# Two-layer network: latent and differential attention, dense feed-forward, mixture of experts

A Trainium2 kernel in Tile, and a series of changes to it. Each change is traced through the code, then its result is given.

The kernel keeps 256 tokens of width 1024 in SBUF as `self.x`, in two blocks of 128 partitions, and passes them through two layers of attention, feed-forward, gating and layer norm. Weights are streamed by DMA into raw tiles and split into a rounded part and a remainder, so that `mm3` builds each product from three TensorE matmuls that accumulate in PSUM. PSUM is shared by a pool `mm` of three slots and a pool `at` of five, which ScalarE and VectorE empty. Root-mean-square norms sum squares through the ScalarE accumulator output and take the inverse root on VectorE with an integer starting guess and three Newton steps. No semaphore is written in the printed code: Tile adds the waits, among them those for the tiles that instructions read and write and for the slots that tiles of one tag share.

## The inputs

The reference program's inputs, by name, type and shape:

~~~text
x: float32 [1, 256, 1024]
p: float32 [2, 1, 256, 256]
positions: int32 [1, 256]
rel_bias_table: float32 [32, 8]
w_in: float32 [2, 1024, 5792]
b_gate: float32 [2, 2048]
lambda_q1: float32 [2, 64]
lambda_k1: float32 [2, 64]
lambda_q2: float32 [2, 64]
lambda_k2: float32 [2, 64]
diff_subln_g: float32 [2, 128]
mla_q_norm_g: float32 [2, 384]
w_uq: float32 [2, 384, 768]
mla_kv_norm_g: float32 [2, 256]
w_ukv: float32 [2, 256, 1024]
w_branch_diff: float32 [2, 1024, 1024]
w_branch_mla: float32 [2, 512, 1024]
w_out: float32 [2, 1024, 1024]
ln_mix_g: float32 [2, 1024]
ln_mix_b: float32 [2, 1024]
dense_w1: float32 [1, 1024, 2816]
dense_w3: float32 [1, 1024, 2816]
dense_w2: float32 [1, 2816, 1024]
router_w: float32 [1, 1024, 8]
expert_w1: float32 [1, 8, 1024, 3584]
expert_w3: float32 [1, 8, 1024, 3584]
expert_w2: float32 [1, 8, 3584, 1024]
w_ple_gate: float32 [2, 1024, 1024]
w_ple_proj: float32 [2, 256, 1024]
ln_ffn_g: float32 [2, 1024]
ln_ffn_b: float32 [2, 1024]
~~~

## The kernel

This version passes the check below. Parts that the changes do not touch are left out, as marked.

~~~python
import math
import numpy as np
import concourse.bass as bass
import concourse.tile as tile
from concourse import mybir
from concourse.masks import make_identity
F32 = mybir.dt.float32
F32R = mybir.dt.float32r
BF16 = mybir.dt.bfloat16
I32 = mybir.dt.int32
U32 = mybir.dt.uint32
AF = mybir.ActivationFunctionType
OP = mybir.AluOpType
AX = mybir.AxisListType
PSUM = bass.MemoryType.PSUM
D = 1024
T = 256
DEPTH = 2
KC = D // 128
H = 8
FF = 2816
NE = 8
EF = 3584
EPS = 1e-5
ALPHA = (2.0 * DEPTH) ** 0.25
NEG = -1e30
MLA_SCALE = 96.0 ** -0.5
MAGIC = 12582912.0
C_DQ, C_DK, C_DV, C_CQ, C_G = 0, 1024, 2048, 3072, 3744
BLK = (slice(0, 128), slice(128, 384))
MM_BUFS = 3
RAW_BUFS = 4
XRAW_BUFS = 5
HL_BUFS = 4
def _pieces(x, bits, n):
    out = []
    for _ in range(n):
        m, e = math.frexp(x)
        p = math.ldexp(round(math.ldexp(m, bits)), e - bits)
        out.append(p)
        x -= p
    return out
def shape_consts():
    inv = np.power(10000.0, -(np.arange(16, dtype=np.float64) / 16.0)).astype(np.float32)
    b = np.arange(32)
    big = 2.0 ** 30
    n = np.arange(0, 4096)
    large = 16 + (np.log(np.maximum(n, 1).astype(np.float32) / np.float32(16))
                  / np.float32(math.log(8.0)) * np.float32(16)).astype(np.int32)
# ... lines 50 to 54 left out
    c[:, 0] = np.tile(lo, 4)
    c[:, 1] = np.tile(hi, 4)
    c[:, 2:18] = inv[None, :]
    return c
class Net:
    def __init__(self, tc, ins, consts, out, tap=None):
        self.tc, self.nc, self.i, self.c, self.out = tc, tc.nc, ins, consts, out
        self.rsum = {}
        self.xp, self.turn = None, 0
        self.tap = tap or (lambda name, ap: None)
    def stream(self, src, a, b):
        nc = self.nc
        if self.xp is not None and self.turn % (RAW_BUFS + XRAW_BUFS) < XRAW_BUFS:
            raw = self.xp.tile([128, 2048], F32, name="raw", tag="xraw", bufs=XRAW_BUFS)
        else:
            raw = self.wp.tile([128, 2048], F32, name="raw", tag="raw", bufs=RAW_BUFS)
# ... lines 71 to 74 left out
        for k0 in range(0, a, step):
            k1 = min(k0 + step, a)
            n = (k1 - k0) * b
            hi = self.wp.tile([128, 1024], F32R, name="whi", tag="whi", bufs=HL_BUFS)
            lo = self.wp.tile([128, 1024], F32R, name="wlo", tag="wlo", bufs=HL_BUFS)
            r = raw[:, k0 * b:k1 * b]
            nc.scalar.copy(hi[:, :n], r)
            nc.vector.tensor_tensor(lo[:, :n], r, hi[:, :n], op=OP.subtract)
            for k in range(k1 - k0):
                hv.append(hi[:, k * b:(k + 1) * b])
                lv.append(lo[:, k * b:(k + 1) * b])
        return hv, lv
    @staticmethod
    def rows(w, k0, nk, c0, ncol):
        return w[k0 * 128:(k0 + nk) * 128, c0:c0 + ncol].rearrange("(k p) n -> p k n", p=128)
    def mm3(self, ps, sh, sl, mh, ml, first, last):
        mm = self.nc.tensor.matmul
        mm(ps, sh, ml, start=first, stop=False)
        mm(ps, sh, mh, start=False, stop=False)
        mm(ps, sl, mh, start=False, stop=last)
    def split(self, hi, lo, src):
        self.nc.scalar.copy(hi, src)
        self.nc.vector.tensor_tensor(lo, src, hi, op=OP.subtract)
    def newton(self, y, v, n):
        nc = self.nc
        nc.vector.tensor_scalar(y.bitcast(I32), v.bitcast(I32), -0.5, float(0x5F3759DF), op0=OP.mult, op1=OP.add)
        t = self.sp.tile([128, 16], F32, name="nt", tag="nt", bufs=3)[:, :n]
        for _ in range(3):
            nc.vector.tensor_tensor(t, y, y, op=OP.mult)
            nc.vector.tensor_tensor(t, t, v, op=OP.mult)
            nc.vector.tensor_scalar(t, t, -0.5, 1.5, op0=OP.mult, op1=OP.add)
            nc.vector.tensor_tensor(y, y, t, op=OP.mult)
    def start(self):
        nc, cp, i = self.nc, self.cp, self.i
        self.x = cp.tile([128, 2, D], F32, name="x")
        for tb in range(2):
            nc.sync.dma_start(self.x[:, tb], i["x"][0, tb * 128:(tb + 1) * 128, :])
        self.ident = cp.tile([128, 128], F32, name="ident")
        make_identity(nc, self.ident)
        self.cst = cp.tile([128, 18], F32, name="cst")
        nc.gpsimd.dma_start(self.cst, self.c)
        vec = self.vec = cp.tile([44, 128], F32, name="vec")
        for r0, nr, nm in ((0, 32, "b_gate"), (32, 6, "mla_q_norm_g"), (38, 4, "mla_kv_norm_g"), (42, 2, "diff_subln_g")):
            nc.gpsimd.dma_start(vec[r0:r0 + nr], i[nm].rearrange("l (a p) -> (l a) p", p=128))
        self.new_xt()
        for tb in range(2):
            self.transpose_x(tb)
    def vectors(self):
        nc, cp, i = self.nc, self.cp, self.i
        pv = self.ap.tile([128, 512], F32, name="pv", tag="at")
        nc.tensor.transpose(pv[:, :44], self.vec, self.ident[:44, :44])
        self.vt = cp.tile([128, 44], F32, name="vt")
        nc.scalar.copy(self.vt, pv[:, :44])
        self.mask = cp.tile([128, 384], F32, name="mask")
        nc.gpsimd.memset(self.mask, 0.0)
        for c0 in (0, 256):
            nc.gpsimd.affine_select(out=self.mask[:, c0:c0 + 128], in_=self.mask[:, c0:c0 + 128],
                                    pattern=[[-1, 128]], compare_op=OP.is_ge, fill=NEG, base=0,
                                    channel_multiplier=1)
    def lambdas(self):
        nc, cp, i = self.nc, self.cp, self.i
        lam = self.mp.tile([128, 2, 2, 2, 64], F32, name="lam", tag="ed", bufs=2)
# ... lines 137 to 140 left out
        self.sg = cp.tile([128, 2], F32, name="sg")
        self.nlam = cp.tile([128, 2], F32, name="nlam")
        lp = self.mp.tile([128, 2, 2, 64], F32, name="lp", tag="em", bufs=2)
        ls = cp.tile([128, 2, 2], F32, name="ls")
        nc.vector.tensor_tensor(lp, lam[:, 0], lam[:, 1], op=OP.mult)
        nc.vector.tensor_reduce(ls, lp, op=OP.add, axis=AX.X)
        le = cp.tile([128, 2, 2], F32, name="le")
        nc.scalar.activation(le, ls, AF.Exp)
        nc.vector.tensor_tensor(self.nlam, le[:, 1], le[:, 0], op=OP.subtract)
        for l in range(DEPTH):
            li = 0.8 - 0.6 * math.exp(-0.3 * l)
            nc.vector.tensor_scalar(self.nlam[:, l:l + 1], self.nlam[:, l:l + 1], -li, None, op0=OP.add)
            nc.vector.tensor_scalar(self.sg[:, l:l + 1], self.vt[:, 42 + l:43 + l], 1.0 - li, None, op0=OP.mult)
    def rope_tables(self):
        nc, cp, i = self.nc, self.cp, self.i
        with self.tc.tile_pool(name="rope", reuse_waits="tile", bufs=1) as rp:
            cst = self.cst
            pi = rp.tile([128, 2], I32, name="pi")
            nc.gpsimd.dma_start(pi, i["positions"].rearrange("o (t p) -> p (o t)", p=128))
            pf = rp.tile([128, 2], F32, name="pf")
            nc.vector.tensor_copy(pf, pi)
            ang = rp.tile([128, 2, 16], F32, name="ang")
            for tb in range(2):
                nc.vector.tensor_scalar(ang[:, tb], cst[:, 2:18], pf[:, tb:tb + 1], None, op0=OP.mult)
            kk, n0, n1 = (rp.tile([128, 2, 16], F32, name=nm) for nm in ("kk", "n0", "n1"))
            def nearest(dst, src, f):
                nc.vector.tensor_scalar(dst, src, f, MAGIC, op0=OP.mult, op1=OP.add)
                nc.vector.tensor_scalar(dst, dst, -MAGIC, None, op0=OP.add)
            def add(dst, src, f):
                nc.vector.scalar_tensor_tensor(dst, src, f, dst, op0=OP.mult, op1=OP.add)
# ... lines 171 to 189 left out
            self.cs = cp.tile([128, 2, 2, 16], F32, name="cs")
# ... lines 191 to 196 left out
    def bias_start(self):
        nc, cp, i = self.nc, self.cp, self.i
        self.bias = self.bp.tile([128, H, 384], F32, name="bias")
        pos = i["positions"]
        bp = self.mp
        tb_ = bp.tile([128, 4, H], F32, name="btab", tag="bt0")
# ... lines 203 to 206 left out
        for n in range(3):
            q = bp.tile([128, 32], BF16, name=f"btp{n}")
# ... lines 209 to 214 left out
        ih_, fh_ = (bp.tile([128, 768], F32, name=nm, tag="ed", bufs=2) for nm in ("bpi", "bpf"))
        ii, ih = ih_.bitcast(I32)[:, 0:ptot], ih_.bitcast(I32)[:, 384:384 + ptot]
        fh, fl = fh_[:, 0:ptot], fh_[:, 384:384 + ptot]
        btmp = bp.tile([128, 4, 8, 128], F32, name="btmp", tag="gt")
# ... lines 219 to 232 left out
    def bias_unit(self, u):
        nc, bp, fl = self.nc, self.mp, self.bpos
        lo, hi = self.cst[:, 0:1], self.cst[:, 1:2]
        qb, ng, k0, g0 = (0, 32, 320, 8 * u) if u < 4 else (1, 64, 256, 8 * (u - 4))
        d, mx = self.btmp[:, 2 * (u % 2)], self.btmp[:, 2 * (u % 2) + 1]
        oh = bp.tile([128, 8, 128], BF16, name="bo", tag="bo", bufs=2)
# ... lines 239 to 243 left out
        ps = self.ap.tile([128, 512], F32, name="bps", tag="at")
# ... lines 245 to 250 left out
        if u in (3, 11):
            for c0 in ((0,) if u == 3 else (256,)):
                nc.gpsimd.affine_select(out=self.bias[:, :, c0:c0 + 128], in_=self.bias[:, :, c0:c0 + 128],
                                        pattern=[[0, H], [-1, 128]], compare_op=OP.is_ge, fill=NEG, base=0,
                                        channel_multiplier=1)
    def transpose_x(self, tb, cs=(0, 1)):
        nc = self.nc
        for k0 in (4 * c for c in cs):
            ps = self.ap.tile([128, 4, 128], F32, name="xps", tag="at")
            for k in range(4):
                nc.tensor.transpose(ps[:, k, :], self.x[:, tb, (k0 + k) * 128:(k0 + k + 1) * 128], self.ident)
            self.split(self.xh[:, k0:k0 + 4, tb * 128:(tb + 1) * 128],
                       self.xl[:, k0:k0 + 4, tb * 128:(tb + 1) * 128], ps)
    def new_xt(self):
        self.xh = self.tp.tile([128, KC, T], F32R, name="xh", tag="xh")
        self.xl = self.tp.tile([128, KC, T], F32R, name="xl", tag="xl")
    def load_bcast(self, pool, tag, nm, l):
        t = pool.tile([128, D], F32, name=nm, tag=tag)
        s = self.i[nm]
        self.nc.gpsimd.dma_start(t, bass.AP(tensor=s.tensor, offset=s.offset + l * D, ap=[[0, 128], [1, D]]))
        return t
    def store(self, tb, c):
        if self.out is not None:
            self.nc.sync.dma_start(self.out[0, tb * 128:(tb + 1) * 128, c * 512:(c + 1) * 512],
                                   self.x[:, tb, c * 512:(c + 1) * 512])
    def residual(self, tb, c, ps, f):
        xv = self.x[:, tb, c * 512:(c + 1) * 512]
        if c == 0:
            self.rsum[tb] = self.sp.tile([128, 2], F32, name="rsum", bufs=2)
        self.nc.vector.scalar_tensor_tensor(xv, xv, f, ps, op0=OP.mult, op1=OP.add,
                                            accum_out=self.rsum[tb][:, c:c + 1])
    def layernorm(self, tb, g, b, after=None):
        nc, sp = self.nc, self.sp
        r = self.x[:, tb]
        s = self.rsum[tb]
        nm = sp.tile([128, 1], F32, name="lnm", bufs=2)
        v = sp.tile([128, 1], F32, name="lv", bufs=2)
        y = sp.tile([128, 1], F32, name="ly", bufs=2)
        t = sp.tile([128, 1], F32, name="lt", bufs=2)
        u = self.mp.tile([128, D], F32, name="lnu", bufs=1)
        w = self.mp.tile([128, D], F32, name="lnw", bufs=1)
        nc.vector.tensor_scalar(nm, s[:, 0:1], s[:, 1:2], -1.0 / D, op0=OP.add, op1=OP.mult)
        nc.scalar.activation(w, r, AF.Square, bias=nm, accum_out=v)
        nc.vector.scalar_tensor_tensor(u, r, nm, g, op0=OP.add, op1=OP.mult)
        nc.vector.tensor_scalar(v, v, 1.0 / D, EPS, op0=OP.mult, op1=OP.add)
        nc.vector.tensor_scalar(y.bitcast(I32), v.bitcast(I32), -0.5, float(0x5F3759DF), op0=OP.mult, op1=OP.add)
        for _ in range(3):
            nc.vector.scalar_tensor_tensor(t, y, v, y, op0=OP.mult, op1=OP.mult)
            nc.vector.tensor_scalar(t, t, -0.5, 1.5, op0=OP.mult, op1=OP.add)
            nc.vector.tensor_tensor(y, y, t, op=OP.mult)
        for c in range(2):
            cs = slice(c * 512, (c + 1) * 512)
            nc.vector.scalar_tensor_tensor(r[:, cs], u[:, cs], y, b[:, cs], op0=OP.mult, op1=OP.add)
            if after:
                after(tb, c)
    def xs(self, ps, hv, lv, k0, nk, tb, ntot, lhs):
        s = slice(tb * 128, (tb + 1) * 128)
        for k in range(nk):
            kk = k0 + k
            self.mm3(ps, lhs[0][:, kk, s], lhs[1][:, kk, s], hv[k], lv[k], kk == 0, kk == ntot - 1)
    def ws(self, ps, hv, lv, a, nk, rhs):
        cs = slice(a * 128, (a + 1) * 128)
        for k in range(nk):
            self.mm3(ps, hv[k][:, cs], lv[k][:, cs], rhs[0][:, k, :], rhs[1][:, k, :], k == 0, k == nk - 1)
    def mixer(self, l):
        nc, i = self.nc, self.i
        w_in = i["w_in"][l]
        mp, sp = self.mp, self.sp
        xt = (self.xh, self.xl)
        first = l == 0
        c = mp.tile([128, 2, 672], F32, name="c", tag="c")
        ss = sp.tile([128, 2, 2], F32, name="css", bufs=1)
        cps = []
        for c0, n in ((C_CQ, 384), (C_CQ + 384, 288)):
            pss = [self.mmp.tile([128, 512], F32, name="cps", tag="mm")[:, :n] for _ in range(2)]
            for k0 in (0, 4):
                hv, lv = self.stream(self.rows(w_in, k0, 4, c0, n), 4, n)
                for tb in range(2):
                    self.xs(pss[tb], hv, lv, k0, 4, tb, KC, xt)
            cps.append(pss)
        if first:
            self.vectors()
        for j, (c0, n) in enumerate(((0, 384), (384, 288))):
            for tb in range(2):
                (nc.vector.tensor_copy if tb else nc.scalar.copy)(c[:, tb, c0:c0 + n], cps[j][tb])
        sq = mp.tile([128, 384], F32, name="csq", tag="em", bufs=2)
        for tb in range(2):
            for j, n in ((0, 384), (1, 256)):
                nc.scalar.activation(sq[:, :n], c[:, tb, 384 * j:384 * j + n], AF.Square, accum_out=ss[:, tb, j:j + 1])
                nc.vector.tensor_scalar(ss[:, tb, j:j + 1], ss[:, tb, j:j + 1], 1.0 / n, EPS, op0=OP.mult, op1=OP.add)
        rs = sp.tile([128, 4], F32, name="crs", bufs=1)
        self.newton(rs, ss.rearrange("p a b -> p (a b)"), 4)
        for tb in range(2):
            for j, n in ((0, 384), (1, 256)):
                cv = c[:, tb, 384 * j:384 * j + n]
                nc.vector.tensor_scalar(cv, cv, rs[:, 2 * tb + j:2 * tb + j + 1], None, op0=OP.mult)
        cth = mp.tile([128, 5, T], F32R, name="cth", tag="cth")
        ctl = mp.tile([128, 5, T], F32R, name="ctl", tag="ctl")
        for j in range(5):
            ps = self.ap.tile([128, T], F32, name="ctp", tag="at")
            for tb in range(2):
                nc.tensor.transpose(ps[:, tb * 128:(tb + 1) * 128], c[:, tb, j * 128:(j + 1) * 128], self.ident)
            g = self.vt[:, 32 + 3 * l + j:33 + 3 * l + j] if j < 3 else self.vt[:, 38 + 2 * l + j - 3:39 + 2 * l + j - 3]
            nc.scalar.mul(cth[:, j], ps, g)
            nc.vector.scalar_tensor_tensor(ctl[:, j], ps, g, cth[:, j], op0=OP.mult, op1=OP.subtract)
        dq = mp.tile([128, H, T], F32, name="dq", tag="dq")
        dk = mp.tile([128, H, T], F32, name="dk", tag="dk")
        def dqk(n):
            dst, c0, g = ((dq, C_DQ), (dk, C_DK))[n // 4] + (n % 4,)
            hv, lv = self.stream(self.rows(w_in, 0, KC, c0 + g * 256, 256), KC, 256)
            ps = self.mmp.tile([128, 2, T], F32, name="dqp", tag="mm")
            for a in range(2):
                self.ws(ps[:, a, :], hv, lv, a, KC, xt)
            nc.scalar.mul(dst[:, 2 * g:2 * g + 2, :], ps, 0.125 if dst is dq else 1.0)
            if first and n >= 2:
                self.bias_unit(n - 2)
# ... lines 367 to 370 left out
        qa = mp.tile([128, 2, H, 96], F32, name="qa", tag="t1")
        ka = mp.tile([128, 2, H, 96], F32, name="ka", tag="t2")
        vm = mp.tile([128, 2, H, 64], F32, name="vm", tag="vm")
        ct = (cth, ctl)
        for g in range(2):
            hv, lv = self.stream(self.rows(i["w_uq"][l], 0, 3, g * 384, 384), 3, 384)
            for tb in range(2):
                ps = self.mmp.tile([128, 512], F32, name="uqp", tag="mm")[:, :384]
# ... lines 379 to 381 left out
        for g in range(2):
            for tb in range(2):
                ps = self.mmp.tile([128, 4, 128], F32, name="ukp", tag="mm")
# ... lines 385 to 396 left out
        qt = mp.tile([96, H, T], F32, name="qt", tag="qt")
        kt = mp.tile([96, H, T], F32, name="kt", tag="kt")
        ob = mp.tile([128, 2, H, 64], F32, name="ob", tag="c")
        obh = mp.tile([128, 4, T], F32R, name="obh", tag="cth")
        obl = mp.tile([128, 4, T], F32R, name="obl", tag="ctl")
        v = mp.tile([128, 2, H, 128], F32, name="v", tag="t1")
        def dv(n):
            g, k0 = n // 2, 4 * (n % 2)
            if k0 == 0:
                self.dvp = [self.mmp.tile([128, 512], F32, name="dvp", tag="mm") for _ in range(2)]
            hv, lv = self.stream(self.rows(w_in, k0, 4, C_DV + g * 512, 512), 4, 512)
            for tb in range(2):
                self.xs(self.dvp[tb], hv, lv, k0, 4, tb, KC, xt)
                if k0:
                    nc.scalar.copy(v[:, tb, 4 * g:4 * g + 4, :].rearrange("p a b -> p (a b)"), self.dvp[tb])
            if first:
                for u in {0: (6,), 1: (7,), 2: (8, 9), 3: (10, 11)}[n]:
                    self.bias_unit(u)
        def qk(h):
            for n, (src, dst) in enumerate(((qa, qt), (ka, kt))):
                ps = self.ap.tile([96, 2, T], F32, name="qkp", tag="at")
                for hh in range(2):
                    for tb in range(2):
                        nc.tensor.transpose(ps[:, hh, tb * 128:(tb + 1) * 128], src[:, tb, h + hh, :], self.ident)
                (nc.scalar.copy if n else nc.vector.tensor_copy)(dst[:, h:h + 2, :], ps)
        qk(0)
        st = self.mla_scores(0, qt, kt)
        for h in range(H):
# ... lines 425 to 430 left out
            if h % 4 == 3:
                j0 = h // 4 * 2
                ps = self.ap.tile([128, 2, T], F32, name="obp", tag="at")
# ... lines 434 to 438 left out
            if h < 4:
                dqk(4 + h)
            else:
                dv(h - 4)
        gt = mp.tile([128, 16, T], F32, name="gt", tag="gt")
        def gates(g):
            hv, lv = self.stream(self.rows(w_in, 0, KC, C_G + g * 256, 256), KC, 256)
            ps = self.mmp.tile([128, 2, T], F32, name="gtp", tag="mm")
            for a in range(2):
                self.ws(ps[:, a, :], hv, lv, a, KC, xt)
                n = 2 * g + a
                nc.vector.tensor_scalar(gt[:, n, :], ps[:, a, :], self.vt[:, 16 * l + n:16 * l + n + 1], None, op0=OP.add)
        oa = mp.tile([128, 2, H, 128], F32, name="oa", tag="t2")
        oss = sp.tile([128, H, 2], F32, name="oss", bufs=1)
        ors = sp.tile([128, H, 2], F32, name="ors", bufs=1)
        oth = mp.tile([128, H, T], F32R, name="oth", tag="qt")
        otl = mp.tile([128, H, T], F32R, name="otl", tag="kt")
        st = self.diff_scores(l, 0, dq, dk)
        for h in range(H):
            cur = st
            if h + 1 < H:
                st = self.diff_scores(l, h + 1, dq, dk)
            self.diff_out(h, cur, v, oa, oss)
            gates((h + 4) % 8)
            if h % 4 == 3:
                h0 = h - 3
                ov = oss[:, h0:h0 + 4].rearrange("p a b -> p (a b)")
                rv = ors[:, h0:h0 + 4].rearrange("p a b -> p (a b)")
                nc.vector.tensor_scalar(ov, ov, 1.0 / 128.0, EPS, op0=OP.mult, op1=OP.add)
                self.newton(rv, ov, 8)
                for b in range(2):
                    nc.vector.tensor_tensor(oa[:, b, h0:h0 + 4, :], oa[:, b, h0:h0 + 4, :],
                                            ors[:, h0:h0 + 4, b:b + 1].to_broadcast([128, 4, 128]), op=OP.mult)
                for a in (0, 2):
                    ps = self.ap.tile([128, 2, T], F32, name="otp", tag="at")
                    for hh in range(2):
                        for tb in range(2):
                            nc.tensor.transpose(ps[:, hh, tb * 128:(tb + 1) * 128], oa[:, tb, h0 + a + hh, :], self.ident)
                    hs = slice(h0 + a, h0 + a + 2)
                    nc.scalar.mul(oth[:, hs], ps, self.sg[:, l:l + 1])
                    nc.vector.scalar_tensor_tensor(otl[:, hs], ps, self.sg[:, l:l + 1], oth[:, hs], op0=OP.mult, op1=OP.subtract)
        self.tap(f"ob{l}", ob)
        self.tap(f"oa{l}", oa)
        for a in (2, 3, 0, 1):
            nc.scalar.activation(gt[:, 4 * a:4 * a + 4], gt[:, 4 * a:4 * a + 4], AF.Sigmoid)
        for g in range(2):
            hv, lv = self.stream(self.rows(i["w_branch_mla"][l], 0, 4, g * 512, 512), 4, 512)
            for a in (0, 2):
                n = 8 + 4 * g + a
                ps = self.mmp.tile([128, 2, T], F32, name="bbp", tag="mm")
# ... lines 489 to 491 left out
        mh = mp.tile([128, KC, T], F32R, name="mh", tag="dq")
        ml = mp.tile([128, KC, T], F32R, name="ml", tag="dk")
        def branch(g):
            hv, lv = self.stream(self.rows(i["w_branch_diff"][l], 0, KC, g * 256, 256), KC, 256)
            ps = self.mmp.tile([128, 2, T], F32, name="bap", tag="mm")
            for a in range(2):
                self.ws(ps[:, a, :], hv, lv, a, KC, (oth, otl))
            cs = slice(2 * g, 2 * g + 2)
            nc.vector.tensor_tensor(gt[:, cs], gt[:, cs], ps, op=OP.mult)
            nc.vector.tensor_tensor(gt[:, cs], gt[:, cs], gt[:, 8 + 2 * g:10 + 2 * g], op=OP.add)
            self.split(mh[:, cs], ml[:, cs], gt[:, cs])
        acc = [[self.ap.tile([128, 512], F32, name="yo", tag="at") for _ in range(2)] for _ in range(2)]
        def wout(k0, g):
            return self.stream(self.rows(i["w_out"][l], k0, 4, g * 512, 512), 4, 512)
# ... lines 506 to 516 left out
    def rope(self, tb, kr, qa, ka):
        tt, sp = self.nc.vector.tensor_tensor, self.sp
        cos, sin = (self.cs[:, s, tb, :] for s in (0, 1))
        t = sp.tile([128, 4, 16], F32, name="rk", bufs=2)
# ... lines 521 to 529 left out
        u = sp.tile([128, 4, H, 16], F32, name="rq", bufs=1)
# ... lines 531 to 536 left out
    def mla_scores(self, h, qt, kt):
        nc, sp = self.nc, self.sp
        s = self.ap.tile([128, 512], F32, name="sm", tag="at")
        for b in range(2):
            nc.tensor.matmul(s[:, BLK[b]], qt[:, h, b * 128:(b + 1) * 128], kt[:, h, 0:128 * (b + 1)], start=True, stop=True)
        e = self.mp.tile([128, 384], F32, name="em", tag="em", bufs=2)
        mx = sp.tile([128, 2], F32, name="mx", bufs=4)
        sm = sp.tile([128, 2], F32, name="smm", bufs=4)
        for b, r in enumerate(BLK):
            nc.vector.tensor_tensor_reduce(e[:, r], s[:, r], self.mask[:, r], 1.0, NEG,
                                           op0=OP.add, op1=OP.max, accum_out=mx[:, b:b + 1])
        nc.vector.tensor_scalar(mx, mx, -MLA_SCALE, None, op0=OP.mult)
        for b, r in enumerate(BLK):
            nc.scalar.activation(e[:, r], e[:, r], AF.Exp, bias=mx[:, b:b + 1], scale=MLA_SCALE, accum_out=sm[:, b:b + 1])
        nc.vector.reciprocal(sm, sm)
        return e, sm
    def mla_out(self, h, st, vm, ob):
        e, sm = st
        self.av(e, vm[:, :, h, :], 64, [(ob[:, b, h, :], sm[:, b:b + 1]) for b in range(2)])
    def diff_scores(self, l, h, dq, dk):
        nc, mp, sp = self.nc, self.mp, self.sp
        e = mp.tile([128, 2, 384], F32, name="ed", tag="ed", bufs=2)
        mx = sp.tile([128, 2, 2], F32, name="mxd", bufs=3)
        sm = sp.tile([128, 2, 2], F32, name="smd", bufs=3)
        cc = sp.tile([128, 2], F32, name="cc", bufs=3)
        for m in range(2):
            s = self.ap.tile([128, 512], F32, name="sd", tag="at")
# ... lines 564 to 567 left out
            for b, r in enumerate(BLK):
                nc.vector.tensor_tensor_reduce(e[:, m, r], s[:, r], self.bias[:, h, r], 1.0, NEG,
                                               op0=OP.add, op1=OP.max, accum_out=mx[:, m, b:b + 1])
            nc.vector.tensor_scalar(mx[:, m], mx[:, m], -1.0, None, op0=OP.mult)
            for b, r in enumerate(BLK):
                nc.scalar.activation(e[:, m, r], e[:, m, r], AF.Exp, bias=mx[:, m, b:b + 1], accum_out=sm[:, m, b:b + 1])
        rc = sp.tile([128, 2, 2], F32, name="rcd", bufs=3)
        nc.vector.reciprocal(rc, sm)
# ... lines 576 to 579 left out
    def diff_out(self, h, st, v, oa, oss):
        e, rc = st
        o = self.av(e[:, 0], v[:, :, h, :], 128, [(oa[:, b, h, :], rc[:, 0, b:b + 1]) for b in range(2)])
        for b in range(2):
            self.nc.scalar.activation(o[:, 2 + b, :], oa[:, b, h, :], AF.Square, accum_out=oss[:, h, b:b + 1])
    def av(self, e, v, n, dst):
        nc = self.nc
        pt = self.ap.tile([128, 4, 128], F32, name="ptp", tag="at")
        for j in range(3):
            nc.tensor.transpose(pt[:, j, :], e[:, j * 128:(j + 1) * 128], self.ident)
        st = self.mp.tile([128, 3, 128], F32, name="pts", tag="pts", bufs=2)
        nc.scalar.copy(st, pt[:, 0:3, :])
        o = self.ap.tile([128, 4, 128], F32, name="avp", tag="at")
# ... lines 593 to 598 left out
    def ple_proj(self, l):
        nc, i = self.nc, self.i
        pt = self.mp.tile([128, 2, 256], F32, name="pt")
        nc.gpsimd.dma_start(pt, i["p"][l, 0].rearrange("(t p) c -> p t c", p=128))
        pth = self.mp.tile([128, 2, T], F32R, name="pth")
        ptl = self.mp.tile([128, 2, T], F32R, name="ptl")
        ps = self.ap.tile([128, 2, T], F32, name="ptps", tag="at")
        for k in range(2):
            for tb in range(2):
                nc.tensor.transpose(ps[:, k, tb * 128:(tb + 1) * 128], pt[:, tb, k * 128:(k + 1) * 128], self.ident)
        self.split(pth, ptl, ps)
        pr = self.mp.tile([128, 2, D], F32, name="pr")
        hv, lv = self.stream(self.rows(i["w_ple_proj"][l], 0, 2, 0, D), 2, D)
        for tb in range(2):
            for g in range(2):
                ps = self.mmp.tile([128, 512], F32, name="prps", tag="mm")
                self.xs(ps, [w[:, g * 512:(g + 1) * 512] for w in hv], [w[:, g * 512:(g + 1) * 512] for w in lv], 0, 2, tb, 2, (pth, ptl))
                nc.scalar.copy(pr[:, tb, g * 512:(g + 1) * 512], ps)
        return pr
    def ple_gate(self, l, pr):
        nc = self.nc
        for g in range(2):
            pss = [self.mmp.tile([128, 512], F32, name="plps", tag="mm") for _ in range(2)]
            for k0 in (0, 4):
                hv, lv = self.stream(self.rows(self.i["w_ple_gate"][l], k0, 4, g * 512, 512), 4, 512)
                for tb in range(2):
                    self.xs(pss[tb], hv, lv, k0, 4, tb, KC, (self.xh, self.xl))
            for tb in range(2):
                gs = slice(g * 512, (g + 1) * 512)
                sg = self.mp.tile([128, 512], F32, name="plsg", bufs=2)
                nc.scalar.activation(sg, pss[tb], AF.Sigmoid)
                nc.vector.tensor_tensor(pr[:, tb, gs], pr[:, tb, gs], sg, op=OP.mult)
                nc.vector.scalar_tensor_tensor(self.x[:, tb, gs], self.x[:, tb, gs], ALPHA, pr[:, tb, gs],
                                               op0=OP.mult, op1=OP.add)
    def dense(self, j):
        nc, i, mp = self.nc, self.i, self.mp
        w1, w3, w2 = (i[k][j] for k in ("dense_w1", "dense_w3", "dense_w2"))
        ng = FF // 256
        def up(g):
            pp = []
            for w in (w1, w3):
                hv, lv = self.stream(self.rows(w, 0, KC, g * 256, 256), KC, 256)
                ps = self.mmp.tile([128, 2, T], F32, name="hps", tag="mm")
                for a in range(2):
                    for k in range(KC):
                        self.mm3(ps[:, a, :], hv[k][:, a * 128:(a + 1) * 128], lv[k][:, a * 128:(a + 1) * 128],
                                 self.xh[:, k, :], self.xl[:, k, :], k == 0, k == KC - 1)
                pp.append(ps)
            h = mp.tile([128, 2, T], F32, name="hf", bufs=2)
            nc.scalar.activation(h, pp[0], AF.Silu)
            nc.vector.tensor_tensor(h, h, pp[1], op=OP.mult)
            hh = mp.tile([128, 2, T], F32R, name="hh", bufs=2)
            hl = mp.tile([128, 2, T], F32R, name="hl", bufs=2)
            self.split(hh, hl, h)
            return hh, hl
        def down(gs):
            w = [self.stream(self.rows(w2, 2 * g, 2, 0, D), 2, D) for g, _ in gs]
            for tb in range(2):
                s = slice(tb * 128, (tb + 1) * 128)
                for (g, (hh, hl)), (hv, lv) in zip(gs, w):
                    for c in range(2):
                        cs = slice(c * 512, (c + 1) * 512)
                        for k in range(2):
                            self.mm3(acc[tb][c], hh[:, k, s], hl[:, k, s], hv[k][:, cs], lv[k][:, cs],
                                     g == 0 and k == 0, g == ng - 1 and k == 1)
                        if g == ng - 1:
                            self.residual(tb, c, acc[tb][c], 1.0)
        prev = []
        for g in range(ng):
            prev.append((g, up(g)))
            if g == 1:
                acc = [[self.ap.tile([128, 512], F32, name="dacc", tag="at") for _ in range(2)] for _ in range(2)]
# ... lines 671 to 673 left out
    def norm_and_transpose(self, nm, l):
        g, b = (self.load_bcast(self.mp, f"ln{k}", f"{nm}_{k}", l) for k in "gb")
        self.new_xt()
        for tb in range(2):
            self.layernorm(tb, g, b, lambda tb, c: self.transpose_x(tb, (c,)))
    def route(self, j):
        nc, i, mp, sp = self.nc, self.i, self.mp, self.sp
        hv, lv = self.stream(self.rows(i["router_w"][j], 0, KC, 0, NE), KC, NE)
        ps = self.ap.tile([128, 512], F32, name="rps", tag="at")
        for k in range(KC):
            self.mm3(ps[:NE, :T], hv[k], lv[k], self.xh[:, k, :], self.xl[:, k, :], k == 0, k == KC - 1)
        lt = mp.tile([NE, T], F32, name="lt")
        nc.vector.tensor_copy(lt, ps[:NE, :T])
        ps = self.ap.tile([128, 512], F32, name="rtp", tag="at")
        for tb in range(2):
            nc.tensor.transpose(ps[:, tb * NE:(tb + 1) * NE], lt[:, tb * 128:(tb + 1) * 128], self.ident[:NE, :NE])
        lg = mp.tile([128, 2, NE], F32, name="lg")
        nc.vector.tensor_copy(lg.rearrange("p a b -> p (a b)"), ps[:, :2 * NE])
        io = self.rp.tile([128, 128], F32, name="io")
        nc.gpsimd.iota(io, pattern=[[1, 128]], base=0, channel_multiplier=0, allow_small_or_imprecise_dtypes=True)
        ut = mp.tile([128, 2, 128], BF16, name="ut")
# ... lines 695 to 697 left out
        v8 = mp.tile([128, 2, 8], F32, name="v8")
        i8 = mp.tile([128, 2, 8], U32, name="i8")
        f8 = mp.tile([128, 2, 8], F32, name="f8")
# ... lines 701 to 704 left out
        gg = mp.tile([128, 2, 2], F32, name="gg")
# ... lines 706 to 710 left out
        eq = mp.tile([128, 2, 2, NE], F32, name="eq")
        m = mp.tile([128, 2, NE], F32, name="mem")
        mb = mp.tile([128, 2, NE], BF16, name="memb")
        self.gate = self.rp.tile([128, 2, NE], F32, name="gate")
# ... lines 715 to 722 left out
        ps = self.ap.tile([128, 512], F32, name="rkp", tag="at")
# ... lines 724 to 728 left out
        sl = self.rp.tile([128, 2, NE], F32, name="sl")
# ... lines 730 to 734 left out
        cf = mp.tile([128, NE + 1], F32, name="cf")
        nc.vector.tensor_copy(cf[:, :NE], ps[:, 16:24])
        nc.vector.tensor_reduce(cf[:, NE:NE + 1], cf[:, :NE], op=OP.max, axis=AX.X)
        self.cnt = self.rp.tile([128, NE + 1], I32, name="cnt")
        nc.vector.tensor_copy(self.cnt, cf)
        self.io = io
        self.sel = self.rp.tile([128, 2, NE, 128], F32R, name="sel")
# ... lines 742 to 744 left out
    def gather(self, e0, n):
        nc = self.nc
        c = n * 128
        gh = self.mp.tile([128, KC, 256], F32R, name="gh")[:, :, :c]
        gl = self.mp.tile([128, KC, 256], F32R, name="gl")[:, :, :c]
        for k in range(KC):
            ps = self.ap.tile([128, 2, 256], F32, name="gps", tag="at")
# ... lines 752 to 758 left out
    def up(self, j, e, g, gh, gl):
        nc = self.nc
        pp = []
        for nm in ("expert_w1", "expert_w3"):
            ps = self.mmp.tile([128, 512], F32, name="mps", tag="mm")
# ... lines 764 to 769 left out
        h = self.mp.tile([128, 512], F32, name="mh", bufs=2)
# ... lines 771 to 773 left out
    def down(self, j, e, g, h, acc, last):
        nc = self.nc
        ps = self.ap.tile([128, 4, 128], F32, name="htp", tag="at")
        for q in range(4):
            nc.tensor.transpose(ps[:, q, :], h[:, q * 128:(q + 1) * 128], self.ident)
        hh = self.mp.tile([128, 4, 128], F32R, name="mhh", bufs=2)
        hl = self.mp.tile([128, 4, 128], F32R, name="mhl", bufs=2)
# ... lines 781 to 790 left out
    def experts(self, j, es, per):
        prev = None
        for n, e in enumerate(es):
# ... lines 794 to 797 left out
            for g in range(EF // 512):
# ... lines 799 to 801 left out
                if g == 0:
                    acc = [self.ap.tile([128, 512], F32, name="macc", tag="at") for _ in range(2)]
# ... lines 804 to 821 left out
    def combine(self, e, acc, last=False):
        nc, mp = self.nc, self.mp
        yh = mp.tile([128, D], F32R, name="yh")
        yl = mp.tile([128, D], F32R, name="yl")
        for c in range(2):
            self.split(yh[:, c * 512:(c + 1) * 512], yl[:, c * 512:(c + 1) * 512], acc[c])
        st = mp.tile([128, T], F32R, name="selt", bufs=2)
        ps = self.ap.tile([128, 512], F32, name="stp", tag="at")
# ... lines 830 to 832 left out
        for tb in range(2):
            for c in range(2):
                cs = slice(c * 512, (c + 1) * 512)
                ps = self.ap.tile([128, 512], F32, name="cbp", tag="at")
                nc.tensor.matmul(ps, st[:, tb * 128:(tb + 1) * 128], yh[:, cs], start=True, stop=False)
                nc.tensor.matmul(ps, st[:, tb * 128:(tb + 1) * 128], yl[:, cs], start=False, stop=True)
                kw = {"accum_out": self.rsum[tb][:, c:c + 1]} if last else {}
                nc.vector.scalar_tensor_tensor(self.x[:, tb, cs], ps, self.gate[:, tb, e:e + 1], self.x[:, tb, cs],
                                               op0=OP.mult, op1=OP.add, **kw)
def body(tc, ins, consts, out, tap=None):
    n = Net(tc, ins, consts, out, tap)
    def pool(name, **kw):
        return tc.tile_pool(name=name, bufs=1, reuse_waits="tile", **kw)
    with pool("const") as cp, pool("small") as sp, pool("weights") as wp, \
            tc.tile_pool(name="mm", bufs=MM_BUFS, space=PSUM) as mmp, tc.tile_pool(name="at", bufs=8 - MM_BUFS, space=PSUM) as ap:
        n.cp, n.sp, n.wp, n.mmp, n.ap = cp, sp, wp, mmp, ap
        with pool("bias") as n.bp, pool("xt") as n.tp:
            for l in range(DEPTH):
# ... lines 851 to 864 left out
        with pool("route") as n.rp:
            with pool("xraw") as xp:
                with pool("pre") as n.mp:
# ... lines 868 to 871 left out
                    n.xth = n.rp.tile([128, 2, D], F32R, name="xth")
                    n.xtl = n.rp.tile([128, 2, D], F32R, name="xtl")
# ... lines 874 to 879 left out
                n.rsum = {tb: sp.tile([128, 2], F32, name=f"rsl{tb}") for tb in range(2)}
# ... lines 881 to 887 left out
_INS = ["x", "p", "positions", "rel_bias_table", "w_in", "b_gate", "lambda_q1", "lambda_k1", "lambda_q2", "lambda_k2",
# ... lines 889 to 891 left out
def kernel(**inputs):
# ... lines 893 to 896 left out
    def external(name, a):
        a = np.ascontiguousarray(a)
        arrays[f"in_{name}_dram"] = a
        return nc.dram_tensor(f"in_{name}_dram", a.shape, mybir.dt.from_np(a.dtype), kind="ExternalInput").ap()
# ... lines 901 to 903 left out
    out = nc.dram_tensor("out_0_dram", (1, T, D), F32, kind="ExternalOutput").ap()
# ... lines 905 to 909 left out
~~~

## The check

Each version is built for the chip and then run in the instruction-level simulator with its race detector on. The run must end, and the outputs must be finite and agree with the reference within bounds. A version can fail by a data race (a PSUM bank conflict among them), a semaphore race, a deadlock, NaN or inf, wrong values, a read of memory that it has not written, or a refusal by the build. The simulator fills memory that was never written with NaN and refuses most reads of bytes that still belong to an earlier tile. Tile gives a tile its slot at its first write; tiles of one tag take their slots in the order in which the code first writes them, while other ready work may be reordered; a deadlock over slots is found when the kernel is built.

## Change 1, to the kernel above

~~~diff
--- before.py
+++ after.py
@@ -625,7 +625,7 @@
                     self.xs(pss[tb], hv, lv, k0, 4, tb, KC, (self.xh, self.xl))
             for tb in range(2):
                 gs = slice(g * 512, (g + 1) * 512)
-                sg = self.mp.tile([128, 512], F32, name="plsg", bufs=2)
+                sg = self.mp.tile([128, 512], F32, name="plsg", bufs=1)
                 nc.scalar.activation(sg, pss[tb], AF.Sigmoid)
                 nc.vector.tensor_tensor(pr[:, tb, gs], pr[:, tb, gs], sg, op=OP.mult)
                 nc.vector.scalar_tensor_tensor(self.x[:, tb, gs], self.x[:, tb, gs], ALPHA, pr[:, tb, gs],
~~~

The change lowers the buffer count of the `plsg` tile in `ple_gate` from two to one, so every pass of the `g` and `tb` loops shares one slot for `sg`. Two things are to be checked: whether each Sigmoid write to `sg` waits until the previous pass's multiply into `pr` has read it, and whether the order of first writes and releases of `sg` and `pss` leaves no circular wait.

`sg` is [128, 512] in F32, 2048 bytes per partition, and the two loops give four passes. In each, `nc.scalar.activation(sg, pss[tb], AF.Sigmoid)` is the only writer and `nc.vector.tensor_tensor(pr[:, tb, gs], pr[:, tb, gs], sg, op=OP.mult)` the only reader; the following `scalar_tensor_tensor` reads `pr` and `self.x`. With one slot, a pass's `sg` receives it at its Sigmoid, and the earlier tile's release depends on all its accessors. The Sigmoid therefore stands behind the previous multiply, across the two engines.

The multiply of one pass needs that pass's `sg` and `pr`, which enters as an argument and is filled by `ple_proj`. It takes nothing from a later pass. The `pss` tiles use tag `mm` with `MM_BUFS = 3`: `g` = 0 takes two, `g` = 1 asks for two more, and one of those waits for a Sigmoid of `g` = 0 to finish its read. That Sigmoid waits for its own matmuls and for work written earlier on its slot. Each wait points backwards in written order, so no circle closes; only overlap is lost.

Verdict: it passes the check.

Result: the version passed the check.

## Change 2, on top of change 1

~~~diff
--- before.py
+++ after.py
@@ -26,6 +26,7 @@
 NEG = -1e30
 MLA_SCALE = 96.0 ** -0.5
 MAGIC = 12582912.0
+RSQRT_MAGIC = float(0x5F3759DF - (1 << 22) - (1 << 30))
 C_DQ, C_DK, C_DV, C_CQ, C_G = 0, 1024, 2048, 3072, 3744
 BLK = (slice(0, 128), slice(128, 384))
 MM_BUFS = 3
@@ -95,15 +96,19 @@
     def split(self, hi, lo, src):
         self.nc.scalar.copy(hi, src)
         self.nc.vector.tensor_tensor(lo, src, hi, op=OP.subtract)
-    def newton(self, y, v, n):
+    def rsqrt(self, y, s, n, d):
         nc = self.nc
-        nc.vector.tensor_scalar(y.bitcast(I32), v.bitcast(I32), -0.5, float(0x5F3759DF), op0=OP.mult, op1=OP.add)
+        a = self.sp.tile([128, 16], F32, name="na", tag="na", bufs=3)[:, :n]
+        nc.vector.tensor_scalar(a, s, -0.5 / d, -0.5 * EPS, op0=OP.mult, op1=OP.add)
+        nc.vector.tensor_scalar(y.bitcast(I32), a.bitcast(I32), -0.5, RSQRT_MAGIC, op0=OP.mult, op1=OP.add)
         t = self.sp.tile([128, 16], F32, name="nt", tag="nt", bufs=3)[:, :n]
         for _ in range(3):
-            nc.vector.tensor_tensor(t, y, y, op=OP.mult)
-            nc.vector.tensor_tensor(t, t, v, op=OP.mult)
-            nc.vector.tensor_scalar(t, t, -0.5, 1.5, op0=OP.mult, op1=OP.add)
-            nc.vector.tensor_tensor(y, y, t, op=OP.mult)
+            if n == 1:
+                nc.vector.scalar_tensor_tensor(t, y, a, y, op0=OP.mult, op1=OP.mult)
+            else:
+                nc.vector.tensor_tensor(t, y, y, op=OP.mult)
+                nc.vector.tensor_tensor(t, t, a, op=OP.mult)
+            nc.vector.scalar_tensor_tensor(y, t, 1.5, y, op0=OP.add, op1=OP.mult)
     def start(self):
         nc, cp, i = self.nc, self.cp, self.i
         self.x = cp.tile([128, 2, D], F32, name="x")
@@ -286,18 +291,12 @@
         nm = sp.tile([128, 1], F32, name="lnm", bufs=2)
         v = sp.tile([128, 1], F32, name="lv", bufs=2)
         y = sp.tile([128, 1], F32, name="ly", bufs=2)
-        t = sp.tile([128, 1], F32, name="lt", bufs=2)
-        u = self.mp.tile([128, D], F32, name="lnu", bufs=1)
-        w = self.mp.tile([128, D], F32, name="lnw", bufs=1)
+        u = self.mp.tile([128, D], F32, name="lnu", bufs=2)
+        w = self.mp.tile([128, D], BF16, name="lnw", bufs=1)
         nc.vector.tensor_scalar(nm, s[:, 0:1], s[:, 1:2], -1.0 / D, op0=OP.add, op1=OP.mult)
         nc.scalar.activation(w, r, AF.Square, bias=nm, accum_out=v)
         nc.vector.scalar_tensor_tensor(u, r, nm, g, op0=OP.add, op1=OP.mult)
-        nc.vector.tensor_scalar(v, v, 1.0 / D, EPS, op0=OP.mult, op1=OP.add)
-        nc.vector.tensor_scalar(y.bitcast(I32), v.bitcast(I32), -0.5, float(0x5F3759DF), op0=OP.mult, op1=OP.add)
-        for _ in range(3):
-            nc.vector.scalar_tensor_tensor(t, y, v, y, op0=OP.mult, op1=OP.mult)
-            nc.vector.tensor_scalar(t, t, -0.5, 1.5, op0=OP.mult, op1=OP.add)
-            nc.vector.tensor_tensor(y, y, t, op=OP.mult)
+        self.rsqrt(y, v, 1, D)
         for c in range(2):
             cs = slice(c * 512, (c + 1) * 512)
             nc.vector.scalar_tensor_tensor(r[:, cs], u[:, cs], y, b[:, cs], op0=OP.mult, op1=OP.add)
@@ -336,14 +335,14 @@
         sq = mp.tile([128, 384], F32, name="csq", tag="em", bufs=2)
         for tb in range(2):
             for j, n in ((0, 384), (1, 256)):
-                nc.scalar.activation(sq[:, :n], c[:, tb, 384 * j:384 * j + n], AF.Square, accum_out=ss[:, tb, j:j + 1])
-                nc.vector.tensor_scalar(ss[:, tb, j:j + 1], ss[:, tb, j:j + 1], 1.0 / n, EPS, op0=OP.mult, op1=OP.add)
+                nc.scalar.activation(sq[:, :n], c[:, tb, 384 * j:384 * j + n], AF.Square, accum_out=ss[:, j, tb:tb + 1])
         rs = sp.tile([128, 4], F32, name="crs", bufs=1)
-        self.newton(rs, ss.rearrange("p a b -> p (a b)"), 4)
+        for j, n in ((0, 384), (1, 256)):
+            self.rsqrt(rs[:, 2 * j:2 * j + 2], ss[:, j], 2, n)
         for tb in range(2):
             for j, n in ((0, 384), (1, 256)):
                 cv = c[:, tb, 384 * j:384 * j + n]
-                nc.vector.tensor_scalar(cv, cv, rs[:, 2 * tb + j:2 * tb + j + 1], None, op0=OP.mult)
+                nc.vector.tensor_scalar(cv, cv, rs[:, 2 * j + tb:2 * j + tb + 1], None, op0=OP.mult)
         cth = mp.tile([128, 5, T], F32R, name="cth", tag="cth")
         ctl = mp.tile([128, 5, T], F32R, name="ctl", tag="ctl")
         for j in range(5):
@@ -464,8 +463,7 @@
                 h0 = h - 3
                 ov = oss[:, h0:h0 + 4].rearrange("p a b -> p (a b)")
                 rv = ors[:, h0:h0 + 4].rearrange("p a b -> p (a b)")
-                nc.vector.tensor_scalar(ov, ov, 1.0 / 128.0, EPS, op0=OP.mult, op1=OP.add)
-                self.newton(rv, ov, 8)
+                self.rsqrt(rv, ov, 8, 128)
                 for b in range(2):
                     nc.vector.tensor_tensor(oa[:, b, h0:h0 + 4, :], oa[:, b, h0:h0 + 4, :],
                                             ors[:, h0:h0 + 4, b:b + 1].to_broadcast([128, 4, 128]), op=OP.mult)
~~~

The change replaces `newton` with `rsqrt`, which works on a negated, halved `a`, regroups `ss` and `rs` by `j`, uses `rsqrt` in `layernorm`, and alters the `lnu` and `lnw` tiles. Two things are to be checked: whether `RSQRT_MAGIC` applied to the bits of the negative `a` yields a valid starting `y`, and whether each `rs` column scales the `c` block whose sum produced it.

`rsqrt` sets `a` to `-0.5 / d` times the sum minus `0.5 * EPS`, which is -v/2 for v = sum/d + EPS. Halving v lowers its exponent by one, 2^23 in the bits, and the sign bit read as I32 is -2^31, so the integer is -2^31 + bits(v) - 2^23. Times -0.5 this gives 2^30 + 2^22 - bits(v)/2, and `RSQRT_MAGIC` removes both powers, leaving 0x5F3759DF - bits(v)/2: the usual guess. VectorE computes in fp32, which rounds the integer by less than 2^8 against a mantissa of 2^23. Each step forms `t` = -v·y²/2 and then y·(1.5 + `t`), Newton's rule, for `n == 1` and otherwise.

The Square of `c[:, tb, 384 * j:384 * j + n]` accumulates into `ss[:, j, tb:tb + 1]`. `rsqrt` on `ss[:, j]` with divisor `n` fills `rs[:, 2 * j:2 * j + 2]`, so column 2j + tb belongs to that block, and the scaling reads `2 * j + tb`. In `layernorm`, BF16 `lnw` is never read, and `v` sums fp32 results as the Trainium skill's "ScalarE activation tables" page states.

Verdict: it passes the check.

Result: the version passed the check.

## Change 3, to the kernel above

~~~diff
--- before.py
+++ after.py
@@ -343,7 +343,7 @@
         for tb in range(2):
             for j, n in ((0, 384), (1, 256)):
                 cv = c[:, tb, 384 * j:384 * j + n]
-                nc.vector.tensor_scalar(cv, cv, rs[:, 2 * tb + j:2 * tb + j + 1], None, op0=OP.mult)
+                nc.vector.tensor_scalar(cv, cv, rs[:, 2 * j + tb:2 * j + tb + 1], None, op0=OP.mult)
         cth = mp.tile([128, 5, T], F32R, name="cth", tag="cth")
         ctl = mp.tile([128, 5, T], F32R, name="ctl", tag="ctl")
         for j in range(5):
~~~

The change alters the column of `rs` that scales each `cv` block in `mixer` from `2 * tb + j` to `2 * j + tb`. Two things are to be checked: whether the column read for each `tb` and `j` holds the factor that `newton` computed from the same block's entry in `ss`, and whether all four columns read are written by `newton` before the scaling.

`ss` is [128, 2, 2], and the Square of block (`tb`, `j`) accumulates into `ss[:, tb, j:j + 1]`. `self.newton(rs, ss.rearrange("p a b -> p (a b)"), 4)` flattens it with `tb` outermost, so `rs` column 2·tb + j holds the factor of that block: columns 0 to 3 belong to (0,0), (0,1), (1,0) and (1,1). The new line reads `2 * j + tb`. Blocks (0,0) and (1,1) still read columns 0 and 3. Block (0,1) reads column 2, the factor of (1,0), and block (1,0) reads column 1, the factor of (0,1).

All four columns are written by `newton` before the scaling, so every factor is finite and ordered; only its owner is wrong. Columns 384 to 639 of `c` for tokens 0 to 127 are divided by the root mean square of the 384-wide block of tokens 128 to 255. The 384-wide block of tokens 128 to 255 takes the 256-wide block's factor from tokens 0 to 127. `cth` and `ctl` carry both wrong scales into the attention projections, and the output departs from the reference.

Verdict: it gives wrong values.

Result: the version gave wrong values.

~~~text
output 0 (1, 256, 1024): relative error 8.556e-01 (under 2e-2 is asked for); farthest at (0, 76, 60): -1.57426118850708 for 2.602339744567871
~~~

## Change 4, on top of change 2

~~~diff
--- before.py
+++ after.py
@@ -342,7 +342,7 @@
         for tb in range(2):
             for j, n in ((0, 384), (1, 256)):
                 cv = c[:, tb, 384 * j:384 * j + n]
-                nc.vector.tensor_scalar(cv, cv, rs[:, 2 * j + tb:2 * j + tb + 1], None, op0=OP.mult)
+                nc.vector.tensor_scalar(cv, cv, rs[:, 2 * tb + j:2 * tb + j + 1], None, op0=OP.mult)
         cth = mp.tile([128, 5, T], F32R, name="cth", tag="cth")
         ctl = mp.tile([128, 5, T], F32R, name="ctl", tag="ctl")
         for j in range(5):
~~~

The change alters the column of `rs` that scales each `cv` block in `mixer` from `2 * j + tb` to `2 * tb + j`, leaving the `ss` writes and the `rsqrt` calls as they are. Two things are to be checked: whether both `rsqrt` calls together write every `rs` column that is read, and whether each column read holds the factor for the same `tb` and `j` as `cv`.

In the version it starts from, the loop `for j, n in ((0, 384), (1, 256)):` calls `self.rsqrt(rs[:, 2 * j:2 * j + 2], ss[:, j], 2, n)`. The call for `j` = 0 writes columns 0 and 1 of `rs`, and the call for `j` = 1 writes columns 2 and 3. The four indices `2 * tb + j` cover 0 to 3, so each column read has been written, and Tile orders the scaling behind those writes.

The Square of block (`tb`, `j`) accumulates into `ss[:, j, tb:tb + 1]`, so `rs` column 2j + tb carries its factor: columns 0 to 3 belong to (`tb`, `j`) = (0,0), (1,0), (0,1), (1,1). The changed line reads column 1 for (0,1), which is the factor of (1,0), and column 2 for (1,0), which is the factor of (0,1). The 256-wide block of tokens 0 to 127 is scaled by the 384-wide block of tokens 128 to 255, and the reverse happens to the other. In these two blocks each row takes another token's norm, over another width. `cth` and `ctl` pass these scales into the attention projections, and finite but wrong values reach the output.

Verdict: it gives wrong values.

Result: the version gave wrong values.

~~~text
output 0 (1, 256, 1024): relative error 8.556e-01 (under 2e-2 is asked for); farthest at (0, 76, 60): -1.5742605924606323 for 2.602339744567871
~~~
